# A change to a kernel

A Trainium2 kernel in raw Bass. Each change is traced through the code before it is run; then its result is given, and at the end why.

## The inputs

From the reference program:

~~~python
D_MODEL = 1024
BATCH = 1
SEQ = 512
DEPTH = 1
N_META = 16
D_MIX = 2 * D_MODEL
D_SSD = D_MIX // 2
SSD_HEAD_DIM = 64
SSD_HEADS = D_SSD // SSD_HEAD_DIM
SSD_GROUPS = 2
SSD_HEADS_PER_GROUP = SSD_HEADS // SSD_GROUPS
SSD_STATE = 128
SSD_CONV = 4
SSD_CHUNK = 256
D_XBC = D_SSD + 2 * SSD_GROUPS * SSD_STATE
D_S5 = D_MIX - D_SSD
S5_GROUP_WIDTH = 16
S5_GROUPS = D_S5 // S5_GROUP_WIDTH
S5_STATE = 64
D_FF = 4 * D_MODEL
D_IN_PROJ = D_SSD + D_XBC + SSD_HEADS + D_S5
NORM_EPS = 1e-5
DT_MIN = 0.001
DT_MAX = 0.1
_first_inputs = first_inputs
_narrow_inputs = first_inputs
DEPTH_2 = 2
CTX_LEN = 256
GRID_W = 64
CONV_DIM = 512
CONV_K = 31
NA_HEADS = 8
HEAD_DIM = 64
NA_DIM = NA_HEADS * HEAD_DIM
NA_KH_MAX = 8
NA_KW = 16
ROPE_THETA = 10000.0
FFN_DIM = 2816
FFN_CONV_K = 3
N_BRANCH = 2
EPS = 1e-6
GLU_END = 2 * CONV_DIM
QKV_END = GLU_END + 3 * NA_DIM
IN_DIM = QKV_END + N_BRANCH * D_MODEL
_drawn_inputs = setup_inputs
def setup_inputs(seed=0):
    out = dict(first_inputs(seed))
    for name, value in second_inputs(seed + 1).items():
        if name != "x":
            out[name + "_2"] = value
    return out
def setup_inputs(seed=0):
    import zlib
    import numpy as np
    out = dict(_drawn_inputs(seed))
    spreads = {}
    factors = {'lam_re': 6.675,
     'ctx_2': 2.748,
     'norm1_g_2': 8.0,
     'conv_dw_b_2': 8.0,
     'conv_ln_g_2': 8.0,
     'conv_ln_b_2': 8.0,
     'na_rpb_2': 8.0,
     'norm2_g_2': 6.392,
     'ffn_dw_b_2': 6.896,
     'final_norm_g_2': 2.837}
    for name, (base, spread) in spreads.items():
        noise = np.random.default_rng([zlib.crc32(name.encode()), seed]).standard_normal(out[name].shape)
        drawn = base * np.exp(spread * noise) if base else spread * noise
        out[name] = jnp.asarray(drawn.astype(out[name].dtype))
    for name, factor in factors.items():
        out[name] = (out[name] * factor).astype(out[name].dtype)
    return out
~~~

## The kernel

This version passes the check below. Parts that the changes do not touch are left out, as marked.

~~~python
import math
import numpy as np
import concourse.bass as bass
import concourse.mybir as mybir
from concourse.alu_op_type import AluOpType as ALU
F32 = mybir.dt.float32
F32R = mybir.dt.float32r
ACT = mybir.ActivationFunctionType
AX = mybir.AxisListType
P = 128
DM = 1024
NT = DM // P
# ... lines 13 to 21 left out
LB = 8
# ... lines 23 to 29 left out
NH, DH = 8, 64
FF2_TILES = 22
CHUNKS2 = [(0, 8), (8, 8), (16, 6)]
GW, GH = 64, 8
NEG = -1e30
ROUND = 12582912.0
TWO_PI_HI, TWO_PI_LO = 6.28125, 2 * math.pi - 6.28125
R = 4
CREDIT = 4
# ... lines 39 to 44 stand in the diff
MIX = {2: (4, 0), 3: (5, 1)}
VEC = {}
def vec_layout():
    at = 0
    for name, n in ([("g_mix", 8), ("cw0", 12), ("cw1", 12), ("cw2", 12), ("cw3", 12), ("cb", 12),
                     ("dtb", 1), ("alog", 1), ("dskip", 8), ("g_ssd", 8), ("b_glu", 16), ("g_s5", 8),
                     ("g_mlp", 8), ("g_final", 8), ("gf2", 8), ("c", 16), ("eps5", 1), ("eps6", 1), ("halfpi", 1), ("one", 1)]
                    + [(f"{n}{l}", k) for l in range(2) for n, k in
                       (("bada", 48), ("n1", 8), ("n2", 8), ("dw", 4 * KTAP), ("dwb", 4), ("lng", 4), ("lnb", 4),
# ... lines 54 to 60 left out
class Steps:
    def __init__(self, sem, names, first=0):
        self.sem, self.names, self.n = sem, names, len(names)
        self.first, self.taken = first, 0
    def part(self, passes):
# ... lines 66 to 70 left out
    def past(self, step, i=0, back=0):
        return (i + (self.first + CREDIT - back)) * self.n + self.names.index(step) + 1
def build(nc, A, out):
    base, K = 16640, 1024
    def at(name, shape, offset, dt=F32):
        assert base + offset + int(np.prod(shape[1:])) * 4 <= 229368, name
        return nc.alloc_sbuf_tensor_at(name, shape, dt, offset=base + offset, align_bytes=4)
    def sem(name):
        return nc.alloc_semaphore(name)
    def steps(name, *names):
        s = Steps(sem(name), names)
        every_steps.append(s)
        return s
    every_steps = []
    wraw = at("wraw", [P, R, 8, P], 0)
    whi = at("whi", [P, R, 8, P], 16 * K, F32R)
    wlo = at("wlo", [P, R, 8, P], 32 * K, F32R)
    O_H, O_HC, O_X = 48 * K, 64 * K, 72 * K
    res = at("res", [P, NT, SEQ], O_H)
    resc = at("resc", [P, NT, CTX], O_HC)
# ... lines 91 to 94 left out
    O_HL = O_HH + 16 * K
    hhi = at("hhi", [P, NT, SEQ], O_HH, F32R)
    hlo = at("hlo", [P, NT, SEQ], O_HL, F32R)
    O_C = O_HL + 16 * K
# ... lines 99 to 101 left out
    O_M = O_V + NVEC * 4
    mod = at("mod", [P, 2, 48, 2], O_M)
    cs = at("cs", [P, 8, 2], O_M + 768)
    gm = at("gm", [P, 2, 2, 8, 2], O_M + 832)
    O_KC = O_M + 832 + 256
    kctx = at("kctx", [P, 4, CTX], O_KC)
    vctx = at("vctx", [P, 2, CONV], O_KC + 4 * K)
    SC = O_KC + 8 * K
    ps = nc.alloc_psum_tensor("ps", [P, 8, 512], F32)
# ... lines 111 to 118 left out
    def col(name, k=0):
        return vec[:, bass.ds(VEC[name][0] + k, 1)]
    def colr(name, n, k=0):
        return vec[:, VEC[name][0] + k:VEC[name][0] + k + n]
    landed = [sem(f"w_landed{s}") for s in range(R)]
    hi_done = [sem(f"w_hi{s}") for s in range(R)]
    lo_done = [sem(f"w_lo{s}") for s in range(R)]
    unit_done = [sem(f"unit_done{s}") for s in range(R)]
    acc_free = [sem(f"acc_free{s}") for s in range(R)]
    s_in = sem("inputs_landed")
    s_cst = sem("const_landed")
# ... lines 130 to 135 stand in the diff
        else:
            with eng.Fori(0, n) as i:
                body(i)
    def acc(s, T):
        return ps[:, 2 * s, 0:T] if T <= 512 else ps[:, 2 * s:2 * s + 2, 0:HALF]
    def flat(ap, T):
        return ap if T <= 512 else ap.rearrange("p (a b) -> p a b", a=2)
    def split_hi(act, g, i=0, rb=0):
# ... lines 144 to 150 stand in the diff
        if g >= N_UNITS:
            return
        s, rnd = slot(g, i, rb)
        pool.wait_ge(hi_done[s], rnd + 1)
        pool.tensor_tensor(wlo[:, s], wraw[:, s], whi[:, s].bitcast(F32), ALU.subtract).then_inc(lo_done[s], 1)
    def pool_units(pool, U, n, per=4):
        def body(i):
            for j in range(per):
                split_lo(pool, U + j + R, i, per // R)
        loop(pool, n, body)
    def act_units(act, U, n, per=4):
        def body(i):
            for j in range(per):
                split_hi(act, U + j + R, i, per // R)
# ... lines 165 to 171 stand in the diff
        for kt in range(nk):
            if ready is not None:
                ready(kt)
            first, end = kt == 0, kt == nk - 1
            if dual:
                parts = [(s + R * (kt // 4), 0, T)]
                first, end = kt % 4 == 0, kt % 4 == 3
            for bank, a, b in parts:
                o = ps[:, bank, 0:b - a]
# ... lines 181 to 183 left out
        last.then_inc(unit_done[s], 1)
    def read_out(g, i=0, rb=0, back=0):
        return slot(g, i, rb)[1] + 2 - back
    def all_freed(eng, U):
        for s in range(R):
            eng.wait_ge(acc_free[s], (U - 1 - s) // R + 2 if U > s else 1)
    NS = SC + 32 * K
# ... lines 191 to 194 left out
    n_sq, n_acc, n_sum, n_root, n_t, n_hi, n_lo, n_fin = (
        steps("norm_square", "sq"), steps("norm_squares_added", "acc"), steps("norm_sum", "sum"),
        steps("norm_root", "root"), steps("norm_scaled", "t"), steps("norm_hi", "hi"),
        steps("norm_lo", "lo"), steps("norm_in_place", "fin"))
    def norm_act(act, n, src, T, eps, ready=None, split=True, shift=None, dst=None):
        for kt in range(NT):
# ... lines 201 to 224 left out
        for kt in range(NT):
# ... lines 226 to 246 left out
        for kt in range(NT):
# ... lines 248 to 268 left out
    uT = at("uT", [P, NT, TM], SC)
    xbc = at("xbc", [P, XBC_TILES, NCH * CHUNK], SC + 4 * NT * TM)
# ... lines 271 to 277 left out
    s_conv = steps("conv", "conv")
    s_cz = sem("conv_pads_zero")
    s_dta, s_dtd = steps("dt_scalar", "exp", "ln"), steps("dt_vector", "absneg", "dt")
    s_xbc = steps("xbc_ready", "x")
    def proj_pe(pe):
# ... lines 283 to 285 left out
        for kt in range(NT):
# ... lines 287 to 290 left out
        loop_u(U_Z, 2, SEQ, N_META)
    def proj_act(act):
        def u_body(i):
            for j in range(4):
                s, rnd = slot(U_U + j, i, 1)
                act.wait_ge(unit_done[s], rnd + 2)
# ... lines 297 to 299 left out
        s, rnd = slot(U_DT)
        act.wait_ge(unit_done[s], rnd + 2)
# ... lines 302 to 309 left out
        def x_body(i):
            for j in range(4):
                m = i * 4 + j
                s, rnd = slot(U_XBC + j, i, 1)
                act.wait_ge(unit_done[s], rnd + 2)
# ... lines 315 to 320 left out
        def z_body(i):
            for j in range(4):
                s, rnd = slot(U_Z + j, i, 1)
                act.wait_ge(unit_done[s], rnd + 2)
                act.activation(zs[:, i * 4 + j], acc(s, SEQ), ACT.Silu).then_inc(acc_free[s], 1)
                split_hi(act, U_Z + j + R, i, 1)
        loop(act, 2, z_body)
    def proj_dve(dve):
# ... lines 329 to 343 left out
        def body(i):
            for j in range(4):
                m = i * 4 + j
                dve.wait_ge(acc_free[(U_XBC + j) % R], read_out(U_XBC + j, i, 1))
                dve.wait_ge(s_xbc.sem, s_xbc.past("x", m, 2))
                o = cac[:, j % 2]
                dve.tensor_scalar(o, cin[:, j % 2, 0:TM], col("cw0", m), col("cb", m), ALU.mult, ALU.add)
                for k in range(1, 4):
                    dve.drain()
                    ins = dve.scalar_tensor_tensor(o, cin[:, j % 2, k:k + TM], col(f"cw{k}", m), o, ALU.mult, ALU.add)
# ... lines 354 to 388 stand in the diff
    xdt = at("xdt", [P, 16, HEAD], XS + 6144)
    xe = at("xe", [P, 16, HEAD], XS + 10240)
    btok = at("btok", [P, 2, STATE], XS + 14336)
    cbm = at("cbm", [P, 2, CHUNK], XS + 15360)
    st = at("st", [P, 16, HEAD], XS + 16384)
    wd = at("wd", [P, 16, CHUNK], O_H)
    ce = at("ce", [P, 16, CHUNK], O_H + 8 * K)
    eb = at("eb", [P, 16, CHUNK], O_HH)
    d_v = steps("ssd_vector", "xc", "bt", "xdt", "dl", "xe", "wm", "yo", "state")
    d_p = steps("ssd_tensor", "xt", "bt", "bc", "y", "st")
    d_a = steps("ssd_scalar", "e", "w", "dte")
# ... lines 400 to 405 stand in the diff
            for m in range(8):
                last = pe.transpose(ps[:, m // 4, (m % 4) * P:(m % 4 + 1) * P], xc[:, m], ident)
            last.then_inc(d_p.sem, 1)
            for g in range(2):
                pe.transpose(ps[:, 2, g * P:(g + 1) * P], xc[:, 8 + g], ident)
            for k in range(2):
                pe.transpose(ps[:, 2, 256 + 16 * k:272 + 16 * k], ads[:, k], ident[0:16, 0:16])
            for g in range(2):
                last = pe.matmul(ps[:, 3, g * P:(g + 1) * P], xc[:, 8 + g], xc[:, 10 + g], start=True, stop=True)
            last.then_inc(d_p.sem, 1)
            for h in range(16):
                last = pe.matmul(bc[:, h], ident[0:16, h:h + 1].to_broadcast([16, P]), ads[:, 0], start=True, stop=True)
            last.then_inc(d_p.sem, 1)
            pe.wait_ge(d_v.sem, d_v.past("wm", c))
            pe.wait_ge(d_g.sem, d_g.past("ce", c))
            for h in range(16):
                o = ps[64 * (h % 2):64 * (h % 2) + 64, h // 8, (h // 2 % 4) * P:(h // 2 % 4 + 1) * P]
                pe.matmul(o, xdt[:, h], wd[:, h], start=True, stop=False)
                last = pe.matmul(o, st[:, h], ce[:, h], start=False, stop=True)
            last.then_inc(d_p.sem, 1)
            for g in range(2):
                last = pe.matmul(ps[:, 2 + g], btok[:, g], xe[:, 8 * g:8 * g + 8].rearrange("p a b -> p (a b)"),
                                 start=True, stop=True)
            last.then_inc(d_p.sem, 1)
        loop(pe, NCH, body)
    def ssd_act(act):
        def body(c):
            act.wait_ge(d_p.sem, d_p.past("bc", c))
            act.wait_ge(d_v.sem, d_v.past("state", c, 1))
            act.activation(eb[:, :], bc, ACT.Exp).then_inc(d_a.sem, 1)
            act.wait_ge(d_v.sem, d_v.past("dl", c))
            act.activation(wd[:, :], wd[:, :], ACT.Exp).then_inc(d_a.sem, 1)
            act.activation(dte[:, :], dte[:, :], ACT.Exp).then_inc(d_a.sem, 1)
        loop(act, NCH, body)
    def ssd_pool(pool):
        def body(c):
            pool.wait_ge(d_a.sem, d_a.past("e", c))
            pool.wait_ge(d_v.sem, d_v.past("xc", c))
            pool.wait_ge(d_p.sem, d_p.past("y", c, 1))
            for g in range(2):
                h = slice(8 * g, 8 * g + 8)
                ins = pool.tensor_tensor(ce[:, h], eb[:, h], xc[:, 10 + g].unsqueeze(1).to_broadcast([P, 8, CHUNK]), ALU.mult)
# ... lines 448 to 453 stand in the diff
            t = bass.ds(c * CHUNK, CHUNK)
            dve.wait_ge(d_p.sem, d_p.past("y", c, 1))
            dve.wait_ge(d_g.sem, d_g.past("ce", c, 1))
            dve.tensor_copy(ads[:, :], ad[:, :, t])
            dve.tensor_copy(xc[:, :], xbc[:, :, t]).then_inc(d_v.sem, 1)
            dve.drain()
            dve.wait_ge(d_p.sem, d_p.past("bt", c))
            dve.wait_ge(d_p.sem, d_p.past("st", c, 1))
# ... lines 462 to 491 left out
        all_freed(dve, U_OUT1)
        dve.tensor_tensor(Y[:, :, CHUNK:], Y[:, :, CHUNK:], zs[:, :], ALU.mult).then_inc(s_yg.sem, 1)
        dve.drain()
    s_yg = steps("ssd_gated", "gated")
# ... lines 496 to 501 left out
    def add_dve(dve, U, n, dst, T, gate=None):
        def body(i):
            for j in range(4):
                s, rnd = slot(U + j, i, 1)
                dve.wait_ge(unit_done[s], rnd + 2)
                m = i * 4 + j
                d = dst[:, m, 0:T]
                if gate is None:
                    ins = dve.tensor_tensor(d, d, ps[:, s, 0:T], ALU.add)
                else:
                    ins = dve.scalar_tensor_tensor(d, ps[:, s, 0:T], gate(m), d, ALU.mult, ALU.add)
                ins.then_inc(acc_free[s], 1)
        loop(dve, n, body)
        dve.drain()
    Z1, Z2, ZB = O_HC, SC + 4 * NT * TM, O_KC
# ... lines 517 to 533 left out
    ka = at("ka", [16, 8, LB, 16], Z2 + 20320)
# ... lines 535 to 541 left out
    e_pa, e_pv = steps("s5_param_scalar", "step", "mag", "sin"), steps("s5_param_vector", "ls", "angle", "done")
    f_v = steps("s5_vector", "ba", "u2s", "ka", "rot", "sp", "y2s", "lo")
    f_p = steps("s5_tensor", "u2", "bat", "k", "u3", "w", "y", "yt")
    f_a = steps("s5_scalar", "us", "bat", "u3", "g", "hi")
# ... lines 546 to 571 left out
    def s5_param_dve(dve):
        dve.wait_ge(s_5in, 48)
        s, rnd = slot(U_OUT1 + 7)
        dve.wait_ge(unit_done[s], rnd + 2)
# ... lines 576 to 640 left out
    def s5_dve(dve):
        def body(i):
            pr = bass.ds(i * 4, 4)
# ... lines 644 to 665 left out
            ins.then_inc(f_v.sem, 1)
            dve.drain()
            dve.wait_ge(f_p.sem, f_p.past("u2", i))
            dve.tensor_copy(u2[0:NB].rearrange("p g k h -> p k g h"),
                                    ps[0:NB, 4:6].rearrange("p a (k g h) -> p (a k) g h", k=4, g=8)).then_inc(f_v.sem, 1)
            dve.wait_ge(f_p.sem, f_p.past("k", i))
            dve.wait_ge(f_d, (i + 1) * 128)
            dve.tensor_tensor(dd[:, :], ident[0:16, 0:16].unsqueeze(1).to_broadcast([16, 8, 16]),
                              d5[:, bass.ds(i * 8, 8)].unsqueeze(2).to_broadcast([16, 8, 16]), ALU.mult)
            dve.tensor_copy(ka[:, :], ps[0:16, 2:4].rearrange("p a (g k h) -> p (a g) k h", g=4, k=8))
            dve.drain()
            dve.tensor_tensor(ka[:, :, 0], ka[:, :, 0], dd[:, :], ALU.add).then_inc(f_v.sem, 1)
# ... lines 678 to 687 left out
            dve.tensor_tensor(td, wr, ei, ALU.mult).then_inc(f_v.sem, 1)
# ... lines 689 to 698 left out
            dve.tensor_tensor(tc, sv[:, 0], ei, ALU.mult)
            dve.tensor_tensor(td, sv[:, 1], er, ALU.mult)
            dve.drain()
            n = NB - 1
            dve.tensor_tensor(spv[:, 0, :, 1:], ta[:, :, 0:n], tb[:, :, 0:n], ALU.subtract)
            dve.tensor_tensor(spv[:, 1, :, 1:], tc[:, :, 0:n], td[:, :, 0:n], ALU.add).then_inc(f_v.sem, 1)
            dve.drain()
            dve.wait_ge(f_p.sem, f_p.past("y", i))
            dve.tensor_copy(y2[0:NB].rearrange("p k g h -> p g k h"),
# ... lines 708 to 713 stand in the diff
        pe.wait_ge(s_m0, 1)
        all_freed(pe, U_GLU)
        def body(i):
            pe.wait_ge(f_a.sem, f_a.past("us", i))
            pe.wait_ge(f_v.sem, f_v.past("rot", i, 1))
            for k in range(LB):
                kk = LB - 1 - k
                last = pe.transpose(ps[0:NB, 4 + kk // 4, (kk % 4) * P:(kk % 4 + 1) * P], us[:, k::LB], ident)
            last.then_inc(f_p.sem, 1)
            pe.wait_ge(f_v.sem, f_v.past("ba", i))
# ... lines 724 to 728 left out
            pe.wait_ge(f_v.sem, f_v.past("ka", i, 1))
# ... lines 730 to 735 left out
            pe.wait_ge(f_v.sem, f_v.past("u2s", i))
            pe.wait_ge(f_v.sem, f_v.past("y2s", i, 1))
            for g in range(8):
                last = pe.transpose(ps[:, 6 + g // 4, (g % 4) * NB:(g % 4 + 1) * NB],
                                    u2[0:NB, g].rearrange("p k h -> p (k h)"), ident[0:NB, 0:NB])
            last.then_inc(f_p.sem, 1)
            pe.wait_ge(f_a.sem, f_a.past("u3", i))
            for p in range(4):
                for r in range(2):
                    for g in range(2):
# ... lines 746 to 751 stand in the diff
                o = ps[0:NB, 6 + p // 2, (p % 2) * 256:(p % 2 + 1) * 256]
                for r in range(2):
                    pe.matmul(o, spv[:, r, p], cab[:, r, p, :, 1:9].rearrange("p g k h -> p g (k h)"), start=r == 0, stop=False)
# ... lines 755 to 765 stand in the diff
        def body(i):
            act.wait_ge(f_p.sem, f_p.past("u2", i, 1))
            act.activation(us[:, :], uT[:, i], ACT.Copy).then_inc(f_a.sem, 1)
            act.wait_ge(f_p.sem, f_p.past("bat", i))
            act.activation(bat[:, :], ps[:, 0:2].rearrange("p r (q m) -> p r q m", q=4), ACT.Copy).then_inc(f_a.sem, 1)
            act.wait_ge(f_p.sem, f_p.past("u3", i))
            act.wait_ge(f_p.sem, f_p.past("y", i, 1))
            act.activation(u3[:, :].rearrange("p (a g) c -> p a (g c)", a=2),
                                   ps[:, 6:8, 0:4 * NB], ACT.Copy).then_inc(f_a.sem, 1)
            act.wait_ge(f_v.sem, f_v.past("ka", i))
            act.wait_ge(f_p.sem, f_p.past("y", i, 1))
            for k in range(LB):
                r0 = 16 * (LB - 1 - k)
                act.dma_start(mt[r0:r0 + 16, :, 16 * k:], ka[:, :, 0:LB - k].rearrange("p g k h -> p g (k h)")).then_inc(f_d, 16)
            act.wait_ge(f_p.sem, f_p.past("yt", i))
            act.wait_ge(f_v.sem, f_v.past("lo", i, 1))
            for b in range(2):
                ins = act.activation(yg[:, :].rearrange("p (c k) -> p k c", k=LB)[:, 4 * b:4 * b + 4],
                                     ps[:, b, 0:4 * NB].rearrange("p (k c) -> p k c", k=4)[:, :, NB0:], ACT.Gelu)
            ins.then_inc(f_a.sem, 1)
            act.drain()
            act.activation(hhi[:, i], yg[:, :], ACT.Copy).then_inc(f_a.sem, 1)
        loop(act, NT, body)
    def s5_ready(pe):
        return lambda kt: pe.wait_ge(f_v.sem, f_v.past("lo", kt))
    sgl = at("sgl", [P, 2, SEQ], SC + 16 * K)
    s5o = at("s5o", [P, NT, SEQ], SC)
    def pairs_pe(pe, U, n, xh, xl, T):
        loop(pe, n, lambda i: [pe_unit(pe, U + j, i, 1, xh, xl, T) for j in range(4)])
    def glu_act(act):
        act.wait_ge(f_v.sem, f_v.past("lo", NT - 1))
        def body(i):
            for j in range(2):
                split_hi(act, U_GLU + 2 * j + R, i, 1)
                s, rnd = slot(U_GLU + 2 * j + 1, i, 1)
                act.wait_ge(unit_done[s], rnd + 2)
                act.wait_ge(acc_free[(U_GLU + 2 * j) % R], read_out(U_GLU + 2 * j, i, 1, 1))
                act.activation(sgl[:, j], ps[:, s, :], ACT.Sigmoid, bias=col("b_glu", i * 2 + j + 8)).then_inc(acc_free[s], 1)
                split_hi(act, U_GLU + 2 * j + 1 + R, i, 1)
        loop(act, 4, body)
    def glu_dve(dve):
        def body(i):
            for j in range(2):
                s, rnd = slot(U_GLU + 2 * j, i, 1)
                dve.wait_ge(unit_done[s], rnd + 2)
                dve.wait_ge(acc_free[(U_GLU + 2 * j + 1) % R], read_out(U_GLU + 2 * j + 1, i, 1))
                ins = dve.scalar_tensor_tensor(s5o[:, i * 2 + j], ps[:, s, :], col("b_glu", i * 2 + j), sgl[:, j], ALU.add, ALU.mult)
                ins.then_inc(acc_free[s], 1)
            dve.drain()
        loop(dve, 4, body)
    rl = at("rl", [P, 2, SEQ], SC)
    m_v, m_h, m_l = steps("mlp_square", "v"), steps("mlp_hi", "hi"), steps("mlp_lo", "lo")
    rv = at("rv", [P, 2, SEQ], SC + 4 * K)
# ... lines 819 to 827 left out
        for kt in range(NT):
            normed("mlp")(pe)(kt)
        loop(pe, 4, chunk)
    def mlp_act(act):
        act.wait_ge(n_hi.sem, n_hi.past("hi", hi_before[NORM["mlp"]] + NT - 1))
        def chunk(c):
            for m in range(8):
                s, rnd = slot(U_FF + m, c, 4)
                act.wait_ge(unit_done[s], rnd + 2)
# ... lines 837 to 845 left out
    def mlp_dve(dve):
        def chunk(c):
# ... lines 848 to 855 left out
            for m in range(8):
                s, rnd = slot(U_FF + 8 + m, c, 4)
                dve.wait_ge(unit_done[s], rnd + 2)
# ... lines 859 to 862 left out
    qT = at("qT", [P, 4, SEQ], SC)
    kT = at("kT", [P, 4, 6 * P], SC + 8 * K)
    vT = at("vT", [P, 6, CONV], SC + 20 * K)
    pex = at("pex", [P, 2, SEQ], O_HH)
    pT = at("pT", [P, 2, SEQ], O_HH + 4 * K)
    osb = at("osb", [P, 4, CONV], SC + 40 * K + 768)
    sm = at("sm", [P, 3, 2], SC + 48 * K + 768)
    biasb = at("biasb", [P, 2, 4, 2 * P], O_HH + 8 * K)
    qst = at("qst", [P, SEQ], O_HL + 8 * K)
    kst = at("kst", [P, 6 * P], O_HL + 10 * K)
    kcs = at("kcs", [P, CTX], O_HL + 13 * K)
    raw = at("raw", [P, 2, SEQ], O_HL + 8 * K)
    rt = at("rt", [P, 2, SEQ], O_HL + 12 * K)
    vraw = at("vraw", [P, 2, SEQ], O_HH + 8 * K)
    ub = at("ub", [P, 4, SEQ + 2 * PADT], SC + 32 * K)
    co = at("co", [P, 4, SEQ], O_HH)
    cn = at("cn", [P, 4, SEQ], SC + 32 * K)
    gs = at("gs", [P, 2, SEQ], O_HH + 8 * K)
    mhi = at("mhi", [P, NT, SEQ], SC, F32R)
    mlo = at("mlo", [P, NT, SEQ], SC + 16 * K, F32R)
    gt = at("gt", [P, 2 * NT, SEQ], SC)
    mv = at("mv", [P, 2, SEQ], SC + 40 * K)
    fa = at("fa", [P, 2, 2, SEQ], SC)
    fs = at("fs", [P, 2, 2, SEQ], SC + 8 * K)
    lsq = at("lsq", [P, 4, SEQ], SC + 40 * K)
    lmu = at("lmu", [P, SEQ], O_HL)
    lrs = at("lrs", [P, SEQ], O_HL + 2 * K)
    s_bias = sem("attn_bias_landed")
    shared = {}
    U_KV = N_B1 + 2 * N_LAYER
    class Pass:
        def __init__(self, key, layer, lat, U):
# ... lines 895 to 900 left out
            def s(name, *names, passes):
                if name not in shared:
                    shared[name] = steps(name, *names)
                return shared[name].part(passes if full or name[:3] in ("qk_", "v_r", "v_t", "v_d") else 0)
# ... lines 905 to 917 left out
            self.f_a, self.f_v, self.f_h = (s("ffn_a", "a", "g", passes=22), s("ffn_v", "h", "lo", passes=22),
# ... lines 919 to 921 left out
        def gain(self, k):
            return lambda kt: gm[:, self.l, k, kt, self.ci:self.ci + 1]
        def modv(self, part):
            return lambda kt: mod[:, self.l, bass.ds(part * 8 + kt, 1), self.ci]
# ... lines 926 to 933 left out
        for kt in range(NT):
# ... lines 935 to 961 left out
    def inproj_act(act, p, glu=True):
        T = p.T
        if glu:
            def gb(i):
                for j in range(2):
                    m = i * 2 + j
                    split_hi(act, p.U + 2 * j + R, i, 1)
                    s, rnd = slot(p.U + 2 * j + 1, i, 1)
                    act.wait_ge(unit_done[s], rnd + 2)
# ... lines 971 to 974 left out
            def qb(i):
                for j in range(4):
                    s, rnd = slot(p.U + 8 + j, i, 1)
                    act.wait_ge(unit_done[s], rnd + 2)
# ... lines 979 to 985 left out
        else:
            for j in range(4):
                s, rnd = slot(p.U + j)
                act.wait_ge(unit_done[s], rnd + 2)
# ... lines 990 to 995 left out
        for j in range(4):
            s, rnd = slot(Uv + j)
            act.wait_ge(unit_done[s], rnd + 2)
# ... lines 999 to 1004 left out
    def inproj_dve(dve, p, glu=True):
        T = p.T
        if glu:
            dve.memset(ub[:, :, 0:PADT], 0.0)
            dve.memset(ub[:, :, PADT + T:2 * PADT + T], 0.0)
            def gb(i):
                for j in range(2):
                    m = i * 2 + j
                    s, rnd = slot(p.U + 2 * j, i, 1)
                    dve.wait_ge(unit_done[s], rnd + 2)
# ... lines 1015 to 1018 left out
        if p.lat:
            for part, dst in ((0, qT), (1, kT)):
                def qb(j2, part=part, dst=dst):
                    for jj in range(2):
                        j = j2 * 2 + jj
                        m = part * 4 + j
# ... lines 1025 to 1028 left out
                        if part == 0:
# ... lines 1030 to 1063 left out
    def conv_dve(dve, p):
# ... lines 1065 to 1068 left out
        def tap(k):
            for m in range(4):
                o = co[:, m, 0:T]
                dve.scalar_tensor_tensor(o, ub[:, m, bass.ds(k + 1, T)], col(f"dw{l}", k * 4 + 4 + m), o, ALU.mult, ALU.add)
# ... lines 1073 to 1081 left out
        ins = dve.tensor_tensor(cn_(p), co[:, :, 0:T], ps[:, 7, 0:T].unsqueeze(1).to_broadcast([P, 4, T]), ALU.subtract)
# ... lines 1083 to 1120 left out
    def attn_pe(pe, p):
        nj, W, nb = attn(p)
        n = 2 * nj
        all_freed(pe, p.U + 20)
        def body(hp):
# ... lines 1126 to 1144 left out
            def values(u):
# ... lines 1146 to 1148 left out
                for b in range(nb):
                    c = bass.ds(hp * P + 64 * h, 64)
# ... lines 1151 to 1172 left out
    def attn_act(act, p):
# ... lines 1174 to 1176 left out
        def body(hp):
            if p.lat:
                act.wait_ge(p.a_max.sem, p.a_max.past("max", hp * n, 1))
                act.dma_start(biasb[:, :], A["attn_bias"][p.l, hp]).then_inc(s_bias, 16)
            def exps(u):
                act.wait_ge(p.a_max.sem, p.a_max.past("max", hp * n + u))
                act.wait_ge(p.a_out.sem, p.a_out.past("out", hp * n + u, 2))
                act.activation(pex[:, u % 2, 0:W], ps[:, 4 + u % 2, 0:W], ACT.Exp, bias=sm[:, 0, u % 2:u % 2 + 1],
                               accum_out=sm[:, 1, u % 2:u % 2 + 1]).then_inc(p.a_exp.sem, 1)
            exps(0)
            for u in range(n):
                if u + 1 < n:
                    exps(u + 1)
                act.wait_ge(p.a_turn.sem, p.a_turn.past("turned", hp * n + u))
                act.wait_ge(p.a_pv.sem, p.a_pv.past("values", hp * n + u, 2))
                act.activation(pT[:, u % 2, 0:W], ps[:, 6 + u % 2, 0:W], ACT.Copy).then_inc(p.a_pt.sem, 1)
# ... lines 1193 to 1198 left out
    def attn_dve(dve, p):
        nj, W, nb = attn(p)
        n = 2 * nj
        def body(hp):
# ... lines 1203 to 1218 left out
            def outp(u):
# ... lines 1220 to 1224 left out
                dve.tensor_scalar(osb[:, j, bass.ds(hp * P + 64 * h, 64)], ps[:, u % 2, 0:64],
# ... lines 1226 to 1244 left out
    def gates_act(act, p):
        def body(i):
            for j in range(4):
                s, rnd = slot(p.U + 20 + j, i, 1)
                act.wait_ge(unit_done[s], rnd + 2)
                act.activation(gt[:, i * 4 + j, 0:p.T], ps[:, s, 0:p.T], ACT.Sigmoid).then_inc(acc_free[s], 1)
                split_hi(act, p.U + 20 + j + R, i, 1)
# ... lines 1252 to 1256 left out
        def body(i):
            for j in range(4):
                m = i * 4 + j
                split_hi(act, p.U + 36 + j + R, i, 1)
                act.wait_ge(p.m_v.sem, p.m_v.past("v", m))
                act.activation(mhi[:, m, 0:p.T], mv[:, j % 2, 0:p.T], ACT.Copy).then_inc(p.m_h.sem, 1)
        loop(act, 2, body)
    def merge_dve(dve, p):
        T = p.T
        all_freed(dve, p.U + 36)
        def body(i):
            for j in range(4):
                m = i * 4 + j
                s, rnd = slot(p.U + 36 + j, i, 1)
                dve.wait_ge(unit_done[s], rnd + 2)
                gc, ga = gt[:, m, 0:T], gt[:, m + NT, 0:T]
                dve.tensor_tensor(gc, ps[:, s, 0:T], gc, ALU.mult)
                dve.tensor_tensor(ga, ps[:, s + R, 0:T], ga, ALU.mult).then_inc(acc_free[s], 1)
                dve.drain()
                v = mv[:, j % 2, 0:T]
                dve.tensor_tensor(v, gc, ga, ALU.add).then_inc(p.m_v.sem, 1)
                dve.wait_ge(p.m_h.sem, p.m_h.past("hi", m))
                dve.tensor_tensor(mlo[:, m, 0:T], v, mhi[:, m, 0:T].bitcast(F32), ALU.subtract).then_inc(p.m_v.sem, 1)
        loop(dve, 2, body)
    def ffn_units(p):
        U = p.U + 52
# ... lines 1283 to 1285 left out
    def ffn_pe(pe, p):
        n1 = p.norm(1)
        for kt in range(NT):
            pe.wait_ge(n_lo.sem, n_lo.past("lo", hi_before[n1] + kt))
        for U, D, t0, n in ffn_units(p):
            loop(pe, n // 2, lambda i: [pe_unit(pe, U + j, i, 1, xhi, xlo, p.T) for j in range(4)])
            for kt in range(n):
                pe.wait_ge(p.f_v.sem, p.f_v.past("lo", t0 + kt))
            loop(pe, 2, lambda i: [pe_unit(pe, D + j, i, 1, hhi, hlo, p.T, n) for j in range(4)])
    def ffn_act(act, p):
        T, l = p.T, p.l
        for U, D, t0, n in ffn_units(p):
            def body(i):
                for j in range(2):
                    t = i * 2 + (t0 + j)
                    for k, name in enumerate("ag"):
                        s, rnd = slot(U + 2 * j + k, i, 1)
                        act.wait_ge(unit_done[s], rnd + 2)
                        act.wait_ge(p.f_v.sem, p.f_v.past("h", t, 2))
                        act.activation(fa[:, j, k, 0:T], ps[:, s, 0:T], ACT.Identity,
                                                 scale=col(f"fw1{l}", t + 22 * k), bias=col(f"fb{l}", t + 22 * k)).then_inc(p.f_a.sem, 1)
                        split_hi(act, U + 2 * j + k + R, i, 1)
                    act.wait_ge(acc_free[(U + 2 * j + 1) % R], read_out(U + 2 * j + 1, i, 1))
                    act.activation(fs[:, j, 0, 0:T], fa[:, j, 1, 0:T], ACT.Silu).then_inc(p.f_h.sem, 1)
                    act.wait_ge(p.f_v.sem, p.f_v.past("h", t))
                    act.activation(hhi[:, i * 2 + j, 0:T], fs[:, j, 1, 0:T], ACT.Copy).then_inc(p.f_h.sem, 1)
            loop(act, n // 2, body)
            act_units(act, D, 2)
    def ffn_dve(dve, p, last=False):
        T, l = p.T, p.l
        for U, D, t0, n in ffn_units(p):
            def body(i):
                for j in range(2):
                    t = i * 2 + (t0 + j)
                    for k, name in enumerate("ag"):
                        s = slot(U + 2 * j + k)[0]
                        dve.wait_ge(p.f_a.sem, p.f_a.past(name, t))
                        o = fa[:, j, k]
                        dve.scalar_tensor_tensor(o[:, 1:T], ps[:, s, 0:T - 1], col(f"fw0{l}", t + 22 * k), o[:, 1:T], ALU.mult, ALU.add)
                        dve.drain()
                        ins = dve.scalar_tensor_tensor(o[:, 0:T - 1], ps[:, s, 1:T], col(f"fw2{l}", t + 22 * k), o[:, 0:T - 1], ALU.mult, ALU.add)
                        ins.then_inc(acc_free[s], 1)
                    dve.wait_ge(p.f_h.sem, p.f_h.past("silu", t))
                    dve.tensor_tensor(fs[:, j, 1, 0:T], fs[:, j, 0, 0:T], fa[:, j, 0, 0:T], ALU.mult).then_inc(p.f_v.sem, 1)
                    dve.wait_ge(p.f_h.sem, p.f_h.past("hi", t))
                    h = i * 2 + j
                    dve.tensor_tensor(hlo[:, h, 0:T], fs[:, j, 1, 0:T], hhi[:, h, 0:T].bitcast(F32), ALU.subtract).then_inc(p.f_v.sem, 1)
            loop(dve, n // 2, body)
            add_dve(dve, D, 2, p.res, T, gate=p.modv(5))
    passes = [Pass("c0", 0, False, N_B1), Pass("l0", 0, True, N_B1 + N_LAYER),
              Pass("c1", 1, False, U_KV), Pass("l1", 1, True, U_KV + 8)]
    assert N_UNITS == U_KV + 8 + N_LAYER
    added = {"c0b": N_B1 + 44, "c1a": N_B1 + N_LAYER - 8, "l0b": N_B1 + N_LAYER + 44,
# ... lines 1339 to 1361 left out
    with nc.Block() as setup:
        @setup.gpsimd
        def _(pool):
            for s in every_steps:
                s.credit(pool)
            for s in range(R):
                pool.nop().then_inc(unit_done[s], 1)
                pool.nop().then_inc(acc_free[s], 1)
            pool.nop().then_inc(f_d, 128)
    with nc.Block() as block:
        @block.sync
        def _(sp):
            sp.dma_start(xin[:, :], A["x0T"]).then_inc(s_in, 16)
# ... lines 1375 to 1383 stand in the diff
                for j in range(n - n % R, n):
# ... lines 1385 to 1399 stand in the diff
            segment(U_KV + 8, N_B1 + N_LAYER, N_LAYER)
            sp.wait_ge(n_fin.sem, n_fin.past("fin", 2 * NT - 1))
            sp.dma_start(out, res[:, :]).then_inc(s_out, 16)
            sp.wait_ge(s_out, 16)
        @block.tensor
        def _(pe):
# ... lines 1406 to 1412 stand in the diff
            add_pe(pe, U_OUT1, 2, hhi, hlo, SEQ, ready=normed("ssd")(pe))
# ... lines 1414 to 1419 stand in the diff
            norm_pe(pe, NORM["mlp"], SEQ)
            mlp_pe(pe)
            norm_pe(pe, NORM["final1"], SEQ)
            for p in passes:
                full = p.key != "c1"
                norm_all("pe", p, 0)(pe)
                inproj_pe(pe, p, full)
                if full:
# ... lines 1428 to 1436 left out
        def _(act):
            act.wait_ge(s_cst, 32)
            act.activation(cs[:, :], colr("c", 16).rearrange("p (k c) -> p k c", c=2), ACT.Silu).then_inc(s_cs, 1)
# ... lines 1440 to 1447 left out
            act.dma_start(res[:, :], A["x0T"][:, :, N_META:]).then_inc(s_x, 16)
            norm_act(act, NORM["ssd"], ysrc, SEQ, "eps5", ready=lambda e, kt: e.wait_ge(s_yg.sem, s_yg.past("gated")), dst=(hhi, hlo))
            act.wait_ge(n_lo.sem, n_lo.past("lo", 2 * NT - 1))
            act.dma_start(pm[:, 0:3], A["s5_lam"]).then_inc(s_5in, 16)
            act.dma_start(bc5[:, :], A["s5_bc"]).then_inc(s_5in, 16)
            act.dma_start(d5[:, :], A["s5_d"]).then_inc(s_5in, 16)
            act_units(act, U_OUT1, 2)
# ... lines 1455 to 1457 left out
            norm_act(act, NORM["s5"], lambda kt: s5o[:, kt], SEQ, "eps5", ready=lambda e, kt: e.wait_ge(acc_free[(U_GLU + 2 * kt) % R], read_out(U_GLU + 2 * kt)))
# ... lines 1459 to 1461 left out
            norm_act(act, NORM["final1"], rsrc, SEQ, "eps5", ready=lambda e, kt: e.wait_ge(acc_free[(N_B1 - 8 + kt) % R], read_out(N_B1 - 8 + kt)), split=False)
            act.dma_start(resc[:, :], A["ctxT"]).then_inc(s_c, 16)
# ... lines 1464 to 1471 left out
                    merge_act(act, p)
                    act_units(act, p.U + 44, 2)
                    norm_all("act", p, 1)(act)
                    ffn_act(act, p)
            norm_act(act, NORM["final2"], rsrc, SEQ, "eps6", ready=lambda e, kt: e.wait_ge(acc_free[(N_UNITS - 8 + kt) % R], read_out(N_UNITS - 8 + kt)), split=False)
        @block.vector
        def _(dve):
            dve.wait_ge(s_cst, 32)
# ... lines 1480 to 1492 stand in the diff
            norm_dve(dve, NORM["mlp"], rsrc, SEQ, g1("g_mlp"))
            mlp_dve(dve)
            norm_dve(dve, NORM["final1"], rsrc, SEQ, g1("g_final"), split=False)
            dve.drain()
            for p in passes:
                full = p.key != "c1"
                norm_all("dve", p, 0)(dve)
                inproj_dve(dve, p, full)
# ... lines 1501 to 1505 left out
                    norm_all("dve", p, 1)(dve)
                    ffn_dve(dve, p)
            norm_dve(dve, NORM["final2"], rsrc, SEQ, g1("gf2"), split=False)
        @block.gpsimd
        def _(pool):
            for g in range(R):
                split_lo(pool, g)
            pool_units(pool, U_U, 2)
# ... lines 1514 to 1520 stand in the diff
    c[:, CONST["ident"]:][:, :P] = np.eye(P)
    c[:, CONST["ones"]:][:, :P] = 1 / DM
    c[:, CONST["ones512"]:][:, :P] = 1 / CONV
    c[:, CONST["tri"]:][:, :P] = i[:, None] <= i[None, :]
    r = np.zeros((P, P))
    for m in range(P):
        if m % 32 < 16:
            r[m + 16, m] = -1
# ... lines 1529 to 1543 left out
def unit_stream(a):
# ... lines 1545 to 1553 left out
    for part in (w[:, o_dt + 16:], dt, w[:, DM:o_dt], w[:, :DM]):
        for u in tiles(part):
# ... lines 1556 to 1570 left out
    assert len(units) == N_B1
# ... lines 1572 to 1643 left out
def arrays_of(a):
# ... lines 1645 to 1651 left out
    out = {
        "x0T": fm(h0), "ctxT": fm(a["ctx_2"][0]), "vecs": packed_vectors(a), "consts": consts(),
        "stream": unit_stream(a), "w_ada": np.concatenate([tiles(a["w_ada_2"][l]) for l in range(2)]),
# ... lines 1655 to 1657 left out
def kernel(**inputs):
# ... lines 1659 to 1662 left out
    A = {k: nc.dram_tensor(k, v.shape, F32, kind="ExternalInput").ap() for k, v in arrays.items()}
    out = nc.dram_tensor("outT", (P, NT, SEQ), F32, kind="ExternalOutput").ap()
    build(nc, A, out)
# ... lines 1666 to 1668 left out
~~~

## The check

Each version is built for the chip and then run in the instruction-level simulator with its race detector on. The run must end, and the outputs must be finite and agree with the reference within bounds. A version can fail by a data race, a semaphore race, a deadlock, NaN or inf, wrong values, a read of memory that it has not written, or a refusal by the build. The simulator fills memory that was never written with NaN and refuses most reads of bytes that still belong to an earlier tile.

## Change 1, to the kernel above

~~~diff
--- before.py
+++ after.py
@@ -39,6 +39,8 @@
 U_U, U_DT, U_XBC, U_Z = 0, 8, 9, 21
 U_OUT1, U_GLU, U_OUT2, U_FF = 29, 37, 53, 61
 N_B1 = U_FF + 4 * 16
+N_ADA = 2 * 48
+U_ADA = U_GLU + R
 N_LAYER = 20 + 24 + 8 + 16 + 8 + 16 + 8 + 12 + 8
 N_UNITS = N_B1 + 3 * N_LAYER + 8
 WIN_AT = [0, 1, 3, 4]
@@ -130,6 +132,8 @@
     s_out = sem("out_landed")
     def slot(g, i=0, rb=0):
         return g % R, g // R + i * rb
+    def raw_round(g, i=0, rb=0):
+        return slot(g, i, rb)[1] + (N_ADA // R if g >= U_ADA else 0)
     def loop(eng, n, body):
         if n == 1:
             body(0)
@@ -144,7 +148,7 @@
         if g >= N_UNITS:
             return
         s, rnd = slot(g, i, rb)
-        act.wait_ge(landed[s], (rnd + 1) * 16)
+        act.wait_ge(landed[s], (raw_round(g, i, rb) + 1) * 16)
         act.wait_ge(unit_done[s], rnd + 1)
         act.activation(whi[:, s], wraw[:, s], ACT.Copy).then_inc(hi_done[s], 1)
     def split_lo(pool, g, i=0, rb=0):
@@ -165,7 +169,7 @@
         loop(act, min(n, (N_UNITS - R - U) // per), body)
     def pe_unit(pe, g, i, rb, xh, xl, T, nk=8, ready=None, dual=False, wide=False, c0=0):
         s, rnd = slot(g, i, rb)
-        pe.wait_ge(lo_done[s], rnd + 1)
+        pe.wait_ge(lo_done[s], raw_round(g if g < U_GLU else g + R, i, rb) + (1 if g < U_GLU else 0))
         pe.wait_ge(acc_free[s], rnd + 1)
         parts = [(s, 0, T)] if not wide else [(2 * s, 0, T)] if T <= 512 else [(2 * s, 0, HALF), (2 * s + 1, HALF, TM)]
         last = None
@@ -354,35 +358,27 @@
                 ins.then_inc(s_conv.sem, 1)
                 dve.drain()
         loop(dve, 3, body)
-    AW = SC + 16 * K
-    s_al = [sem(f"ada_landed{s}") for s in range(4)]
-    s_ap, s_ad, s_cs = steps("ada_products", "m"), sem("ada_done"), sem("silu_c")
-    araw = at("araw", [P, 4, 8, P], O_HC)
-    def ada_pe(pe):
-        pe.wait_ge(s_cs, 1)
-        all_freed(pe, U_OUT1)
-        def body(i):
-            for s in range(4):
-                pe.wait_ge(s_al[s], (i + 1) * 16)
-                o = ps[:, 7, bass.ds((i * 4 + s) * 2, 2)]
-                for kt in range(8):
-                    last = pe.matmul(o, araw[:, s, kt], cs[:, kt], start=kt == 0, stop=kt == 7)
-                last.then_inc(s_ap.sem, 1)
-        loop(pe, 24, body)
+    s_ac, s_cs = sem("ada_columns_copied"), sem("silu_c")
+    def ada_pe(pe, i, part):
+        for j in range(R):
+            g = U_ADA + 4 * part + j
+            s, rnd = slot(g, i, 3)
+            pe.wait_ge(landed[s], (rnd + 1) * 16)
+            for kt in range(8):
+                last = pe.matmul(ps[:, 3, 8 * part + 2 * j:8 * part + 2 * j + 2], wraw[:, s, kt], cs[:, kt], start=kt == 0, stop=kt == 7)
+            last.then_inc(lo_done[s], 1)
     def ada_dve(dve):
-        dve.wait_ge(s_ap.sem, s_ap.past("m", 95))
-        v = ps[:, 7, 0:192].rearrange("p (l m c) -> p l m c", l=2, c=2)
         for l in range(2):
             b = colr(f"bada{l}", 48).unsqueeze(2).to_broadcast([P, 48, 2])
-            dve.tensor_tensor(mod[:, l], v[:, l], b, ALU.add)
+            dve.tensor_tensor(mod[:, l], mod[:, l], b, ALU.add)
         dve.drain()
         for l in range(2):
             for k, off in ((0, 8), (1, 32)):
                 g = colr(f"n{k + 1}{l}", 8).unsqueeze(2).to_broadcast([P, 8, 2])
                 dve.tensor_scalar(gm[:, l, k], mod[:, l, off:off + 8], 1.0, None, ALU.add)
                 dve.drain()
-                ins = dve.tensor_tensor(gm[:, l, k], gm[:, l, k], g, ALU.mult)
-        ins.then_inc(s_ad, 1)
+                dve.tensor_tensor(gm[:, l, k], gm[:, l, k], g, ALU.mult)
+        dve.drain()
     Y = at("Y", [P, NT, NCH * CHUNK], O_HC)
     XS = O_X + 12288
     xc = at("xc", [P, XBC_TILES, CHUNK], XS)
@@ -400,6 +396,7 @@
     d_g = steps("ssd_gpsimd", "ce")
     bc = ps[:, 4:8].rearrange("p a (h l) -> p (a h) l", h=4)
     def ssd_pe(pe):
+        all_freed(pe, U_OUT1)
         def body(c):
             pe.wait_ge(d_v.sem, d_v.past("xc", c))
             pe.wait_ge(d_v.sem, d_v.past("state", c, 1))
@@ -448,6 +445,8 @@
             ins.then_inc(d_g.sem, 1)
         loop(pool, NCH, body)
     def ssd_dve(dve):
+        s, rnd = slot(U_Z + 7)
+        dve.wait_ge(unit_done[s], rnd + 2)
         dve.memset(st[:, :], 0.0)
         dve.wait_ge(s_xbc.sem, s_xbc.past("x", XBC_TILES - 1))
         def body(c):
@@ -708,6 +707,9 @@
                                     ps[0:NB, 6:8].rearrange("p a (g k h) -> p (a g) k h", g=4, k=8)).then_inc(f_v.sem, 1)
             dve.wait_ge(f_a.sem, f_a.past("hi", i))
             dve.tensor_tensor(hlo[:, i], yg[:, :], hhi[:, i].bitcast(F32), ALU.subtract).then_inc(f_v.sem, 1)
+            s, rnd = slot(U_ADA + 11, i, 3)
+            dve.wait_ge(lo_done[s], rnd + 1)
+            dve.tensor_copy(mod[:, :].rearrange("p l m c -> p (l m c)")[:, bass.ds(i * 24, 24)], ps[:, 3, 0:24]).then_inc(s_ac, 1)
             dve.drain()
         loop(dve, NT, body)
     def s5_pe(pe):
@@ -746,6 +748,8 @@
                         last = pe.matmul(ps[64 * g:64 * g + 64, 4 + r, p * NB:(p + 1) * NB],
                                          bat[:, r, p, 64 * g:64 * g + 64], u3[:, 2 * p + g], start=True, stop=True)
             last.then_inc(f_p.sem, 1)
+            pe.wait_ge(f_v.sem, f_v.past("ka", i))
+            ada_pe(pe, i, 0)
             pe.wait_ge(f_v.sem, f_v.past("sp", i))
             pe.wait_ge(f_d, (i + 2) * 128)
             for p in range(4):
@@ -755,11 +759,13 @@
                 for g in range(2):
                     last = pe.matmul(o[:, g * P:(g + 1) * P], u3[:, 2 * p + g], mt[:, 2 * p + g], start=False, stop=g == 1)
             last.then_inc(f_p.sem, 1)
+            ada_pe(pe, i, 1)
             pe.wait_ge(f_v.sem, f_v.past("y2s", i))
             for k in range(LB):
                 last = pe.transpose(ps[:, k // 4, (k % 4) * NB:(k % 4 + 1) * NB],
                                     y2[0:NB, k].rearrange("p g h -> p (g h)"), ident[0:NB, 0:NB])
             last.then_inc(f_p.sem, 1)
+            ada_pe(pe, i, 2)
         loop(pe, NT, body)
     def s5_act(act):
         act.wait_ge(s_m0, 1)
@@ -1375,9 +1381,9 @@
             sp.dma_start(vec[:, :], A["vecs"]).then_inc(s_cst, 16)
             sp.dma_start(cst[:, :], A["consts"]).then_inc(s_cst, 16)
             def load(g, row, i=0, rb=0):
-                s, rnd = slot(g, i, rb)
+                s = g % R
                 if g >= R:
-                    sp.wait_ge(lo_done[s], rnd)
+                    sp.wait_ge(lo_done[s], raw_round(g, i, rb))
                 sp.dma_start(wraw[:, s], A["stream"][row]).then_inc(landed[s], 16)
             def segment(g, row, n):
                 loop(sp, n // R, lambda i: [load(g + j, i * R + (row + j), i, 1) for j in range(R)])
@@ -1385,15 +1391,14 @@
                     load(g + j, row + j)
             for g in range(R):
                 load(g, g)
-            segment(R, R, U_OUT1)
-            s, rnd = slot(U_Z + 7)
-            sp.wait_ge(unit_done[s], rnd + 2)
+            segment(R, R, U_ADA - R)
             def ada(i):
-                for s in range(4):
-                    sp.wait_ge(s_ap.sem, s_ap.past("m", i * 4 + s, 4))
-                    sp.dma_start(araw[:, s], A["w_ada"][i * 4 + s]).then_inc(s_al[s], 16)
-            loop(sp, 24, ada)
-            segment(U_OUT1 + R, U_OUT1 + R, N_B1 - U_OUT1 - R)
+                for j in range(R):
+                    s, rnd = slot(U_ADA + j, i, 1)
+                    sp.wait_ge(lo_done[s], rnd)
+                    sp.dma_start(wraw[:, s], A["w_ada"][i * R + j]).then_inc(landed[s], 16)
+            loop(sp, N_ADA // R, ada)
+            segment(U_ADA, U_ADA, N_B1 - U_ADA)
             segment(N_B1, N_B1, N_LAYER)
             segment(N_B1 + N_LAYER, N_B1, N_LAYER)
             segment(U_KV, N_B1 + N_LAYER + 12, 8)
@@ -1406,7 +1411,6 @@
             pe.wait_ge(s_cst, 32)
             norm_pe(pe, NORM["mix"], TM)
             proj_pe(pe)
-            ada_pe(pe)
             ssd_pe(pe)
             norm_pe(pe, NORM["ssd"], SEQ)
             pe.wait_ge(d_v.sem, d_v.past("state", NCH - 1))
@@ -1414,6 +1418,7 @@
             s5_pe(pe)
             for kt in range(NT):
                 pe.wait_ge(f_v.sem, f_v.past("lo", kt))
+            pe.wait_ge(s_ac, NT)
             pairs_pe(pe, U_GLU, 4, hhi, hlo, SEQ)
             norm_pe(pe, NORM["s5"], SEQ)
             add_pe(pe, U_OUT2, 2, xhi, xlo, SEQ, ready=normed("s5")(pe))
@@ -1480,13 +1485,13 @@
             dve.wait_ge(s_in, 16)
             norm_dve(dve, NORM["mix"], lambda kt: xin[:, kt], TM, g1("g_mix"))
             proj_dve(dve)
-            ada_dve(dve)
             ssd_dve(dve)
             norm_dve(dve, NORM["ssd"], ysrc, SEQ, g1("g_ssd"), dst=(hhi, hlo))
             dve.wait_ge(s_x, 16)
             add_dve(dve, U_OUT1, 2, res, SEQ)
             s5_param_dve(dve)
             s5_dve(dve)
+            ada_dve(dve)
             glu_dve(dve)
             norm_dve(dve, NORM["s5"], lambda kt: s5o[:, kt], SEQ, g1("g_s5"))
             add_dve(dve, U_OUT2, 2, res, SEQ)
@@ -1514,7 +1519,8 @@
             split_lo(pool, U_DT + R)
             pool_units(pool, U_XBC, 5)
             ssd_pool(pool)
-            pool_units(pool, U_OUT1, (N_UNITS - R - U_OUT1) // R)
+            pool_units(pool, U_OUT1, 2)
+            pool_units(pool, U_GLU, (N_UNITS - R - U_GLU) // R)
 def consts():
     c = np.zeros((P, NCONST), np.float32)
     i = np.arange(P)
~~~

### Trace

1. Hunks in order.
 - Constants: `N_ADA = 96`, `U_ADA = 41`.
 - `raw_round` adds 24 to the round for g >= 41; `split_hi` uses it on `landed`, and `pe_unit` uses it on `lo_done`.
 - `araw`, `s_al`, `s_ap`, `s_ad` and the bank 7 products are removed. The new `ada_pe` reads `wraw` and `cs`, writes bank 3 columns 0..23 and increments `lo_done`. `ada_dve` works in place on `mod`.
 - `ssd_pe` gains `all_freed(pe, U_OUT1)`; `ssd_dve` gains a `unit_done` wait.
 - `s5_dve` copies bank 3 to `mod` and increments `s_ac`.
 - `s5_pe` calls `ada_pe` three times per trip.
 - The SP stream is re-ordered; PE waits for `s_ac`; `ada_dve` moves after `s5_dve`; the Pool loop is split in two.

2. Order in the raw slots. SP loads units 0..3, then `segment(R, R, U_ADA - R)`: n = 37, so nine trips give 4..39 and the tail gives 40. Then come 24 trips of four ada tiles, then `segment(U_ADA, U_ADA, 84)` for 41..124. Slot 1 gets units 1, 5, ..., 37 (ten), slots 2 and 3 likewise (38 and 39 last), and slot 0 gets 0, 4, ..., 40 (eleven). `slot(41)` is (1, 10) and `slot(44)` is (0, 11). The first ada load therefore waits for `lo_done[1] >= 10` or `lo_done[0] >= 11`, exactly when the last ordinary unit of that slot has been subtracted. Unit 41 waits for 10 + 24 = 34 and unit 44 for 35, which counts all 24 ada tiles. No load overwrites a slot still being read: for an ordinary unit `split_lo` follows `hi_done`, so both its readers of `wraw` are past; for an ada tile the last matmul that reads it increments `lo_done`.

3. `landed`. `split_hi` for 41 waits for (10 + 24 + 1) * 16 = 560, the 35th load of slot 1. `ada_pe` at i = 0, part = 0, j = 0 waits for 11 * 16, the 11th load. A middle trip, i = 4, part 1: g = 45, round 11 + 12 = 23, waiting for 24 * 16; ada round 3*4 + 1 = 13 follows ten loads, so it is load 24. The last, i = 7, part 2, j = 3: g = 52, slot 0, round 13 + 21 = 34, load 35, which is 11 + 24. All agree.

4. Can a loop base below 41 run past 41 and miss the added 24? `act_units(act, U_OUT1, 2)` covers bases 33..36 with i = 0..1, ending at 40. The z loop ends at 32. `glu_act` begins at 41. For Pool, `pool_units(U_OUT1, 2)` gives 33..40 and the next starts at 41 with (493 - 41)//4 = 113 trips; 2 + 113 = 115 is the former (493 - 33)//4. No unit is lost or repeated.

5. `pe_unit`. For g < 37 the wait is round + 1; the U_OUT1 loop ends at 36. For g = 37 it is `raw_round(41)` = 34, meaning ten subtractions plus 24 ada tiles. For g = 40 it is `raw_round(44)` = 35. For g = 41, `raw_round(45)` = 35 on slot 1, its own subtraction. These values are right; ada touches only `wraw`, so `whi` and `wlo` of 37..40 survive until GLU.

6. Is `lo_done` a semaphore race, with Pool and PE both incrementing? On slot 1 Pool's tenth increment precedes the ada load (SP wait 10), which precedes `landed`, which precedes PE's increment. Pool's increment for unit 41 needs its load, which waits for 34. The two producers never have increments in flight together. DVE's wait, `slot(U_ADA + 11, i, 3)`, asks `lo_done[0] >= 14 + 3i`; after trip i the count is 11 + 3(i + 1), the same, and only PE can supply it. The last is 35, before unit 44 can be loaded.

7. Deadlock? The first four ada loads need units 37..40 subtracted. `split_hi` of 37 waits for `unit_done[1] >= 10`: credit 1 plus nine units through 33. Those finish in `add_pe(U_OUT1)`, before `s5_pe`; ScalarE runs `act_units(U_OUT1, 2)` after the ssd norm, independently of ada. In trip i PE then waits for `ka` of i, which DVE produces from "k" and earlier work, already issued by PE. ScalarE's `mt` transfers follow `ka` and release "y". DVE's added wait comes after its "lo", when "yt" is issued and only `ada_pe(i, 2)` remains. PE does not need the next DVE trip to reach it. SP refills one slot per PE increment. No cycle.

8. Bank 3 in s5. The "k" results are read by `dve.tensor_copy(ka[:, :], ps[0:16, 2:4]...)`, so `ada_pe(i, 0)` writing bank 3 could collide. `pe.wait_ge(f_v.sem, f_v.past("ka", i))` stands before it, and that increment follows the copy and a drain. Conversely, could the next trip's "k" overwrite columns 0..23 before the `mod` copy? The wait printed right before "k" is only `ka` of i - 1, which is not enough. However, PE has earlier passed `f_v.past("ba", i)` for the new trip, and DVE issues that "ba" after the old trip's copy and `dve.drain()`. That orders it.

9. Other bank users in the trip: u2 and w use banks 4 and 5, u3 and y use 6 and 7, bat and yt use 0 and 1. None reaches bank 3 while parts 1 and 2 write it. Each group of eight matmuls starts with `start=kt == 0` and closes before the next; the Trainium skill says a first matmul clears bits and not data, so earlier columns stay. After the loop `pe.wait_ge(s_ac, NT)` demands eight copies before unit 39 writes bank 3.

10. Values. The tile index is 12i + 4*part + j, the PSUM column is twice its remainder, and the copy goes to `bass.ds(i * 24, 24)`: flat (l, m, c) order, eight trips giving 192. Tile 48 falls at i = 4, column 96, which is l = 1. Bias and gain follow with drains between dependent operations. VectorE may read PSUM; the [P, 2] fp32 moving operand is the removed code's.

11. Removed waits. `pe.wait_ge(s_cs, 1)` is gone, so who orders `cs`? Its Silu is ScalarE's first activation; PE waits for many later ScalarE increments (`f_a` "us" among them), and the Trainium skill calls that queue strict FIFO. `s_ad` and `AW` vanish; no printed line still names them, and unprinted lines cannot be judged. `mod` and `gm` are read in the later passes, after DVE's own drains.

12. The old ada block also held DVE back until projection ended. The new wait `unit_done[0] >= 9` (credit plus units 0, 4, ..., 28) covers every projection matmul, as the Trainium skill states matmuls complete in program order. So `st` and `xc` cannot overwrite operands PE still reads. `xbc` is covered by `s_xbc`, and `zs` by `all_freed(dve, U_OUT1)` later. PE's transposes and matmuls into banks 0..3 now follow `all_freed(pe, U_OUT1)` in `ssd_pe`. `Y` no longer shares its bytes with `araw`.

13. Weighing: every count matches, and the slots, the shared semaphore and bank 3 are ordered. The riskiest new access is the `mod` copy against the next "k" write, closed by "ba" after `dve.drain()`. What remains is an unprinted use of a removed name. The forecast is that the version passes.

Verdict before the run: it passes the check (chance of passing: 88 in 100).

### Result

The version passed the check.

## Why change 1 passed

A near version failed with a data race:

~~~text
PsumBankConflict: PSUM bank conflict (core 0): PE WRITE(ps) and the earlier DVE READ(ps) both use PSUM bank 3, partitions 0-31, and nothing orders them: the earlier instruction is DVE instruction #765 and engine PE is only synchronized with DVE instructions through #764.
Prior Instruction I-12582 : DVE TensorCopy out=[dt.float32@mod_60_set:R[DVE_tmp_12587][[192, 128], [1, 24]]] in=[dt.float32@ps_set+1536:[[4096, 128], [1, 24]]] 
[cut]
~~~

From that version to this one:

~~~diff
--- before.py
+++ after.py
@@ -359,5 +359,5 @@
                 dve.drain()
         loop(dve, 3, body)
-    s_ad, s_cs = sem("ada_done"), sem("silu_c")
+    s_ac, s_cs = sem("ada_columns_copied"), sem("silu_c")
     def ada_pe(pe, i, part):
         for j in range(R):
@@ -378,6 +378,6 @@
                 dve.tensor_scalar(gm[:, l, k], mod[:, l, off:off + 8], 1.0, None, ALU.add)
                 dve.drain()
-                ins = dve.tensor_tensor(gm[:, l, k], gm[:, l, k], g, ALU.mult)
-        ins.then_inc(s_ad, 1)
+                dve.tensor_tensor(gm[:, l, k], gm[:, l, k], g, ALU.mult)
+        dve.drain()
     Y = at("Y", [P, NT, NCH * CHUNK], O_HC)
     XS = O_X + 12288
@@ -710,5 +710,5 @@
             s, rnd = slot(U_ADA + 11, i, 3)
             dve.wait_ge(lo_done[s], rnd + 1)
-            dve.tensor_copy(mod[:, :].rearrange("p l m c -> p (l m c)")[:, bass.ds(i * 24, 24)], ps[:, 3, 0:24])
+            dve.tensor_copy(mod[:, :].rearrange("p l m c -> p (l m c)")[:, bass.ds(i * 24, 24)], ps[:, 3, 0:24]).then_inc(s_ac, 1)
             dve.drain()
         loop(dve, NT, body)
@@ -1419,4 +1419,5 @@
             for kt in range(NT):
                 pe.wait_ge(f_v.sem, f_v.past("lo", kt))
+            pe.wait_ge(s_ac, NT)
             pairs_pe(pe, U_GLU, 4, hhi, hlo, SEQ)
             norm_pe(pe, NORM["s5"], SEQ)
~~~

The new risk is bank 3 changing owner. PE writes ada products into `ps[:, 3, ...]`, and DVE copies `ps[:, 3, 0:24]` to `mod`. Inside the loop PE cannot overwrite early. It waits for `f_v.past("ba", i)`, which DVE issues after the previous trip's copy and `dve.drain()`.

The loop exit has no such wait. GLU unit 39 has slot 3 and writes bank 3. Its other waits do not cover the last copy:
- `f_v.past("lo", kt)` is met by the subtract just before the copy.
- `lo_done[3] >= 34` is met by ten subtractions plus 24 increments from PE.
- `acc_free[3] >= 10` is met by the credit plus units 3 to 35.

`.then_inc(s_ac, 1)` with `pe.wait_ge(s_ac, NT)` closes it: eight copies, eight increments.

The near version lacked that pair. Its message says PE was synchronized through DVE #764 while the copy is #765, which fits "lo" then copy. The PE writer is cut; unit 39 is the likely one. The deciding rule comes from the message, and the Trainium skill's PSUM page agrees: PE and DVE accesses to one bank and quadrant must be ordered.

The other counts also hold: 34 and 35 for `lo_done`, 14 + 3i for the copy.

On a chip. No chip run of this version is shown, and a pass in the simulator leaves that open.

The trace in hindsight. Step 9's last sentence decided it: `pe.wait_ge(s_ac, NT)` demands eight copies before unit 39 writes bank 3, the place where the near version failed. The recount agrees: units 4 to 40 then 41 to 124, load 24 at i = 4, load 35 last, `lo_done` 34 and 35, 113 + 2 = 115 Pool trips, `unit_done[0] >= 9`.

Step 13 ranked the next "k" write as riskiest; the near run shows the loop exit was where the order was once missing. Step 8 relied on "ba" and "k" work partly in left-out lines, and step 11 left unprinted uses of removed names open; the pass settles the build and simulated run only.

To carry over. When PE work is interleaved into a loop and a second engine drains its PSUM bank last in each trip, check the loop exit separately: the next writer of that bank needs a wait that covers the drain itself, not only the instruction before it.
